# A change to a kernel

A Trainium2 kernel in raw Bass. Each change is traced through the code before it is run; then its result is given, and at the end why.

## The inputs

From the reference program:

~~~python
D_MODEL = 1024
BATCH = 1
SEQ = 256
DEPTH = 2
MIX_WIDTH = D_MODEL
LRU_WIDTH = MIX_WIDTH // 2
LRU_BLOCKS = 8
LRU_BLOCK_DIM = LRU_WIDTH // LRU_BLOCKS
CONV_WIDTH = 4
LRU_C = 8.0
N_HEADS = 8
HEAD_DIM = (MIX_WIDTH - LRU_WIDTH) // N_HEADS
N_KV = 2
Q_PER_KV = N_HEADS // N_KV
NSA_WIDTH = N_HEADS * HEAD_DIM
KV_WIDTH = N_KV * HEAD_DIM
N_BRANCHES = 3
CMP_BLOCK = 32
CMP_STRIDE = 16
SEL_BLOCK = 64
SEL_TOPN = 16
WINDOW = 512
Q_BLOCK = 128
FORCE_BONUS = 1e4
NEG = -1e30
PEER_HEADS = 8
PEER_KEYS = 128
PEER_TOPK = 16
PEER_KEY_DIM = 128
N_EXPERTS = PEER_KEYS * PEER_KEYS
PEER_CHUNK = 512
IN_SPLITS = (LRU_WIDTH, LRU_WIDTH, NSA_WIDTH, KV_WIDTH, KV_WIDTH, KV_WIDTH, KV_WIDTH, KV_WIDTH, KV_WIDTH, N_HEADS * N_BRANCHES)
IN_COLS = sum(IN_SPLITS)
ALPHA = (2 * DEPTH) ** 0.25
BETA = (8 * DEPTH) ** -0.25
LN_EPS = 1e-5
DEPTH_2 = 1
GRID_W = 64
CTX_LEN = 256
EPS = 1e-6
N_MOD = 6
MLA_V = 128
MLA_HEADS = D_MODEL // MLA_V
MLA_NOPE = 128
MLA_ROPE = 64
ROPE_BASE = 10000.0
def setup_inputs(seed=0):
    out = dict(first_inputs(seed))
    for name, value in second_inputs(seed + 1).items():
        if name != "x":
            out[name + "_2"] = value
    return out
def setup_inputs(seed=0):
    import zlib
    import numpy as np
    out = dict(_drawn_inputs(seed))
    spreads = {}
    factors = {'lru_ba': 8.0,
     'lru_bx': 7.646,
     'cmp_pos_k': 7.918,
     'cmpk_b1': 8.0,
     'cmpk_b2': 200.0,
     'cmpv_b1': 3.554,
     'gn_lru_g': 3.535,
     'gn_nsa_g': 3.478,
     'ctx_2': 3.578,
     'norm_mix_g_2': 8.0,
     'mla_q_norm_g_2': 8.0,
     'mla_kv_norm_g_2': 8.0,
     'hg_lb_logits_2': 4.856,
     'hg_norm_g_2': 6.984,
     'norm_ffn_g_2': 16.516,
     'b_router_2': 33.584,
     'b_gate_up_2': 64.0,
     'b_down_2': 200.0,
     'final_norm_g_2': 27.806}
    for name, (base, spread) in spreads.items():
        noise = np.random.default_rng([zlib.crc32(name.encode()), seed]).standard_normal(out[name].shape)
        drawn = base * np.exp(spread * noise) if base else spread * noise
        out[name] = jnp.asarray(drawn.astype(out[name].dtype))
    for name, factor in factors.items():
        out[name] = (out[name] * factor).astype(out[name].dtype)
    return out
~~~

## The kernel

This version passes the check below. Parts that the changes do not touch are left out, as marked.

~~~python
from contextlib import ExitStack
import numpy as np
import concourse.bass as bass
from concourse import mybir
F32 = mybir.dt.float32
BF16 = mybir.dt.bfloat16
F32R = mybir.dt.float32r
U32 = mybir.dt.uint32
I32 = mybir.dt.int32
ALU = mybir.AluOpType
ACT = mybir.ActivationFunctionType
AX = mybir.AxisListType
MUL, ADD, SUB, MAX, MIN, EQ = ALU.mult, ALU.add, ALU.subtract, ALU.max, ALU.min, ALU.is_equal
ALPHA = 4.0 ** 0.25
NSLOT = 3
PIECE = 4096
HALF = PIECE // 2
HELD = 64
# ... lines 19 to 23 left out
FREE = 1 << 20
SLOTS = 64
EXTRA = 15
LEVELS = [64, 32, 16, 8, 4, 2, 1]
# ... lines 28 to 33 left out
NP_COLS = 1939
(Q_NMG, Q_QNG, Q_KVG, Q_LBL, Q_HGN, Q_NFG, Q_BR, Q_WR, Q_FNG) = (
    0, 8, 14, 16, 48, 49, 57, 89, 345)
# ... lines 37 to 47 left out
        self.sem, self.at, self.e, self.n, self.known = sem, at, None, 0, {}
    def begin(self, e):
        self.e, self.n, self.known = e, 0, {}
    def wait_ge(self, sem, n):
        if n > self.known.get(sem, 0):
            self.known[sem] = n
            if self.e is not None:
                self.e.wait_ge(sem, n)
    def settle(self, lag):
        self.wait_ge(self.sem, self.n - lag)
    def mark(self, *key):
        self.at.put(key if len(key) > 1 else key[0], self.sem, self.n)
class Tensor(Engine):
    def one(self, o, l, r, start, stop, tell):
        if self.e is not None:
            i = self.e.matmul(o, l, r, start=start, stop=stop)
            if tell:
                i.then_inc(self.sem, 1)
        self.n += tell
    def mm(self, o, pairs):
        n = len(pairs)
        for i, (l, r) in enumerate(pairs):
            self.one(o, l, r, i == 0, i == n - 1, i == n - 1)
    def tr(self, o, src, ident):
        n = src.shape[0]
        if self.e is not None:
            self.e.transpose(o, src, ident[0:n, 0:n]).then_inc(self.sem, 1)
        self.n += 1
class Scalar(Engine):
    def act(self, o, i, f, bias=None, scale=1.0, acc=None):
        self.settle(0)
        kw = {}
        if bias is not None:
            kw["bias"] = bias
        if acc is not None:
            kw["accum_out"] = acc
        if self.e is not None:
            self.e.activation(o, i, f, scale=scale, **kw).then_inc(self.sem, 1)
        self.n += 1
class Vector(Engine):
    def tt(self, o, a, b, op, lag=0):
        self.settle(lag)
        if self.e is not None:
            self.e.tensor_tensor(o, a, b, op).then_inc(self.sem, 1)
        self.n += 1
    def ts(self, o, a, s1, s2, o1, o2, lag=0):
# ... lines 94 to 99 left out
    def stt(self, o, a, s, b, o1, o2, lag=0):
        self.settle(lag)
        if self.e is not None:
            self.e.scalar_tensor_tensor(out=o, in0=a, scalar=s, in1=b, op0=o1, op1=o2).then_inc(self.sem, 1)
        self.n += 1
    def cp(self, o, i, lag=0):
# ... lines 106 to 114 left out
    def recip(self, o, i, lag=0):
        self.settle(lag)
        if self.e is not None:
            self.e.reciprocal(o, i).then_inc(self.sem, 1)
        self.n += 1
    def memset(self, o, v, lag=0):
# ... lines 121 to 124 left out
    def scan(self, o, a, b, v, o1, o2, lag=0):
# ... lines 126 to 129 left out
    def bn_stats(self, o, i, lag=0):
# ... lines 131 to 134 left out
    def bn_aggr(self, o, i, lag=0):
# ... lines 136 to 139 left out
    def max8(self, o, i, lag=0):
# ... lines 141 to 144 left out
    def find8(self, o, v, i, lag=0):
# ... lines 146 to 149 left out
    def drop8(self, o, v, i, by, lag=0):
# ... lines 151 to 154 left out
    def where(self, o, mask, i, lag=0):
# ... lines 156 to 163 left out
class Slots:
    def __init__(self, bufs, at):
        self.bufs, self.at, self.place = list(bufs), at, {}
        self.restart()
    def restart(self):
        self.n, self.tenant = 0, [None] * len(self.bufs)
    def follow(self, other, first):
        self.n, self.tenant = 0, other.tenant[first:first + len(self.bufs)]
    def take(self, *key):
        i = self.n % len(self.bufs)
        self.n += 1
        before, self.tenant[i], self.place[key] = self.tenant[i], key, i
        return self.bufs[i], self.at["back", before] if before else (None, 0)
    def of(self, *key):
        return self.bufs[self.place[key]] if key in self.place else self.bufs[0]
    def back(self, q, *key):
        self.at.put(("back", key), q.sem, q.n)
class Ring:
    def __init__(self, places, at):
        self.places, self.at, self.place = list(places), at, {}
        self.restart(len(places))
    def restart(self, first):
        self.tenant = [None] * (2 * len(self.places))
# ... lines 187 to 189 left out
    def take(self, cols, *key):
        wide = cols > HALF
        if wide and self.n % 2:
            self.n += 1
        i = self.turns[self.n % len(self.turns)]
        self.n += 1 + wide
        before = [k for k in self.tenant[i:i + 1 + wide] if k]
        self.tenant[i:i + 1 + wide] = [key] * (1 + wide)
        self.place[key] = i
        return i, [self.at["back", k] for k in before]
    def half(self, i):
        return self.places[i // 2][:, i % 2 * HALF:]
    def of(self, *key):
        return self.half(self.place.get(key, 0))
# ... lines 204 to 206 left out
    def back(self, q, *key):
        self.at.put(("back", key), q.sem, q.n)
def bc(ap, axis, n):
    ap = ap.unsqueeze(axis)
    shape = list(ap.shape)
    shape[axis] = n
    return ap.broadcast_to(shape)
def build(nc, d, out):
    with ExitStack() as ctx:
        def sb(name, cols, dt=F32):
            return ctx.enter_context(nc.sbuf_tensor(name, [128, cols], dt))
        def sem(name):
            return ctx.enter_context(nc.semaphore(name))
        at = Marks()
        P = Tensor(sem("pe_steps"), at)
        V = Vector(sem("dve_steps"), at)
        A = Scalar(sem("act_steps"), at)
        G = Vector(sem("pool_steps"), at)
        S = Sync(None, at)
        with nc.sbuf_tensor("ring", [128, NSLOT * PIECE], F32) as ring_t:
# ... lines 227 to 229 left out
        xT_t = sb("xT", 2048)
        cst = sb("cst", NC_COLS)
        pp = sb("pp", NP_COLS)
        mq = sb("mq", 64)
        mod_t = sb("mod", 96)
        sc_t = sb("sc", 256)
        mod = mod_t[:, :].rearrange("p (j v) -> p j v", v=2)
# ... lines 237 to 243 left out
        bank = [ctx.enter_context(nc.psum_tensor(f"bank{i}", [128, 512], F32)) for i in range(8)]
        x3 = xtok[:, :].rearrange("p (t n) -> p t n", t=2)
        xT = xT_t[:, :].rearrange("p (c t) -> p c t", c=8)
        top = [0]
        def ar(cols, dt=F32):
            a = top[0]
            top[0] += (cols + 7) // 8 * 8
            assert top[0] <= ARENA, (top[0], ARENA)
            return arena[:, a:a + cols]
        def ar3(a, b):
            return ar(a * b).rearrange("p (a b) -> p a b", a=a)
        def ar4(a, b, c):
            return ar(a * b * c).rearrange("p (a b c) -> p a b c", a=a, b=b)
        ident = cst[:, C_ID:C_ID + 128]
        ones = cst[:, C_ONE:C_ONE + 128]
        iota = cst[:, C_IOTA:C_IOTA + 128]
        def par(c, n=1):
            return pp[:, c:c + n]
        ring = Ring([ring_t[:, i * PIECE:(i + 1) * PIECE] for i in range(NSLOT)], at)
        s_ring = [sem(f"ring{i}_landed") for i in range(2 * NSLOT)]
        fills = [0] * (2 * NSLOT)
# ... lines 265 to 270 stand in the diff
            i, before = ring.take(cols, *key)
            load_at(i, before, src, cols, *key)
        def load_at(i, before, src, cols, *key):
# ... lines 274 to 276 left out
            S.dma(ring.half(i)[:, 0:cols], src, s_ring[i])
            at.put(("landed", key), s_ring[i], 16 * fills[i])
        def once(dst, src, *key):
            name = "_".join(str(k) for k in key)
# ... lines 281 to 286 left out
        def after_stage(q, *stage):
            for name in "PVAG":
                q.wait_ge(*at[("end", name, *stage)])
# ... lines 290 to 297 left out
        def to_xT_act(tk, bufs, *key):
            for a in (0, 4):
                b = bufs.of("xT", a, tk, *key)
                A.wait_ge(*at[("xT turned", a, tk, *key)])
# ... lines 302 to 312 left out
        def layer_norm_dve(form, z, ln, st, mv, dst, *key):
            for t in range(2):
# ... lines 315 to 320 left out
                V.wait_ge(*at["landed", ln])
# ... lines 322 to 334 left out
        gates = ar3(2, 24)
# ... lines 336 to 365 left out
        def mix_first(q, l, *names):
            if l == 0:
                for k in names:
                    q.wait_ge(*at["landed", (k,)])
# ... lines 370 to 394 left out
        def pe_mod_turn(j):
            b, (s, n) = banks.take("modT", j)
            P.wait_ge(s, n)
            P.wait_ge(*at["mod rows", j])
            P.tr(b[:, 0:128], mod_rows[j % 2], ident)
            P.mark("mod turned", j)
        def pe_mod(j):
# ... lines 402 to 405 left out
            P.wait_ge(*at["landed", ("w_mod", j)])
# ... lines 407 to 414 left out
        def dve_mod_turn(j):
            b = banks.of("modT", j)
            V.wait_ge(*at["mod turned", j])
# ... lines 418 to 420 left out
        def dve_mod(j):
            if j % 6:
                dve_mod_turn(j - 1)
            V.wait_ge(*at["mod", j])
# ... lines 425 to 427 left out
        def act_silu(l):
            if l == 0:
                A.wait_ge(*at["landed", ("mq",)])
# ... lines 431 to 465 left out
        def pe_compress(l, n_):
            b, (s, n) = banks.take("cmp", l, n_)
            P.wait_ge(s, n)
            P.wait_ge(*at["landed", ("cmp_w1", l, n_)])
# ... lines 470 to 503 left out
        def pe_in(l, j, half):
            P.wait_ge(*at["landed", ("w_inA", l, j)])
# ... lines 506 to 514 left out
        def pe_in_half(l, j, tk, half):
            P.wait_ge(*at["landed", ("w_inA", l, j)])
            w = ring.of("w_inA", l, j)[:, 0:PIECE].rearrange("p (c n) -> p c n", c=8)
            ts_ = slice(tk * 128, tk * 128 + 128)
# ... lines 519 to 530 left out
        def pe_tok(l):
            P.wait_ge(*at["landed", ("w_inB", l)])
# ... lines 533 to 556 left out
        def pe_project_out(l, k, tk, yT, *made):
            P.wait_ge(*at[made])
            P.wait_ge(*at["landed", ("w_out", l, k)])
# ... lines 560 to 567 left out
        def pe_mixing(l):
            mix_before(P, l)
            if l == 0:
                banks.restart()
                P.wait_ge(*at["landed", ("xT",)])
# ... lines 573 to 630 left out
            for hf in range(2):
                to_xT_pe(x3, hf, turn_banks, "mix", l)
                P.wait_ge(*at["xT got", 0, "mix", l])
                pe_query(l, 0, 0, hf)
            end_stage(P, "P", "mix", l)
        def dve_softplus(l):
            lam = par(P_LAM, 4)
            V.wait_ge(*at["landed", ("pp", l)])
# ... lines 639 to 654 left out
        def dve_scores(l, i):
# ... lines 656 to 659 left out
            bias = cst[:, C_CB + tk * 120:C_CB + tk * 120 + 120].rearrange("p (h c) -> p h c", h=8) \
                if br == 0 else alibi[:, :, 256 - nk:256]
            V.wait_ge(*at["landed", ("alibi", l)])
            if i >= 2:
                V.wait_ge(*at["s read", l, i - 2])
# ... lines 665 to 750 left out
        def dve_recur(l):
            V.wait_ge(*at["root", l])
# ... lines 753 to 776 left out
        def dve_mixing(l):
# ... lines 778 to 818 left out
            V.wait_ge(*at["lru rms", l])
# ... lines 820 to 833 left out
            V.wait_ge(*at["nsa rms", l])
# ... lines 835 to 848 left out
        def act_turns(l, i):
# ... lines 850 to 853 left out
            for kt in range(nt):
                for h0 in (0, 4):
                    A.wait_ge(*at["p turned", l, i, kt, h0])
# ... lines 857 to 891 left out
        def act_mixing(l):
            mix_before(A, l)
            A.wait_ge(*at["landed", ("pp", l)])
# ... lines 895 to 924 left out
            A.wait_ge(*at["lru sum", l])
# ... lines 926 to 1020 left out
        def pe_stage1(l, c):
            P.wait_ge(*at["landed", ("u", l, c // 2)])
# ... lines 1023 to 1035 left out
        def pe_build(l, n):
# ... lines 1037 to 1039 left out
            P.wait_ge(*at["gates hot", l, n])
# ... lines 1041 to 1043 left out
        def pe_stage2(l, c):
# ... lines 1045 to 1047 left out
            for tk in range(2):
                for dh in range(2):
                    ts_, ds_ = slice(tk * 128, tk * 128 + 128), slice(dh * 512, dh * 512 + 512)
# ... lines 1051 to 1058 left out
        def pe_query(l, j, tk, hf):
            P.wait_ge(*at["landed", ("wq", l, j)])
# ... lines 1061 to 1074 left out
        def pe_peer(l):
# ... lines 1076 to 1114 left out
            else:
                for tk in range(2):
                    to_xT_pe(x3, tk, banks, "peer", l)
                    P.wait_ge(*at["xT got", 0, "peer", l])
# ... lines 1119 to 1172 left out
        def dve_gate(l, n):
# ... lines 1174 to 1177 left out
            first = 32 * q % HELD
# ... lines 1179 to 1206 left out
        def dve_peer(l):
# ... lines 1208 to 1221 left out
            for tk in range(2):
                V.wait_ge(*at["chosen turned", l, tk])
# ... lines 1224 to 1264 left out
        def act_stage1(l, c):
            A.wait_ge(*at["up", l, c])
            if c >= ROUTED:
                A.wait_ge(*at["gates split", l])
# ... lines 1269 to 1272 left out
        def act_split_u(l, c):
            if c not in turn:
                return
            A.wait_ge(*at["landed", ("u", l, c // 2)])
# ... lines 1277 to 1286 left out
        def act_split_v(l, c):
            A.wait_ge(*at["landed", ("vt", l, c // 2)])
# ... lines 1289 to 1356 left out
        def kp_(n):
            a = keep[0]
            keep[0] += n
            assert keep[0] <= 2048
            return xtok[:, a:a + n]
# ... lines 1362 to 1367 stand in the diff
        mark_r = top[0]
        x_rstd = ar(512)
        mark0 = top[0]
        x_sq = [ar3(8, 256) for _ in range(2)]
# ... lines 1372 to 1396 left out
        fb = [ar4(2, 4, 256) for _ in range(2)]
# ... lines 1398 to 1401 left out
        S3 = pp[:, NQ_COLS + 1024:NQ_COLS + 1536].rearrange("p (c v) -> p c v", c=4)
        att = ar3(8, 128)
        Eb = [ar(1024) for _ in range(2)]
        qc = ar3(4, 256)
# ... lines 1406 to 1411 stand in the diff
        SC = 192.0 ** -0.5
        lo64, hi64, all128 = slice(0, 64), slice(64, 128), slice(0, 128)
# ... lines 1414 to 1417 left out
        def q_tasks(hh):
            return [("q", hh, ct) for ct in range(4)]
        def v_tasks(hh):
            return [("v", hh, ct) for ct in range(4)]
        def gate_tasks(hh):
            return [("ga", hh, ct) for ct in range(4)] + [("gb", hh, ct) for ct in range(4)]
# ... lines 1424 to 1426 left out
        def task_src(kind, k):
            if kind == "f":
                hh, r = units[k]
# ... lines 1430 to 1434 left out
        def pe_task(kind, k, ct):
            P.wait_ge(*at["landed", ("w_hg", kind, k)])
# ... lines 1437 to 1448 left out
        def act_task(kind, k, ct):
            b = banks.of(kind, k, ct)
            A.wait_ge(*at["hg", kind, k, ct])
            if kind == "f":
                if k >= 1:
                    A.wait_ge(*at["cum", k - 1])
                if k >= 2:
                    A.wait_ge(*at["unit read", k - 2])
# ... lines 1457 to 1459 left out
            else:
                if kind == "q" and k:
                    A.wait_ge(*at["unit weighed", 1])
                if kind in ("ga", "gb") and k:
                    A.wait_ge(*at["half", 0])
# ... lines 1465 to 1474 left out
        def act_context(i):
            if i == 2:
                after_h(A)
                A.wait_ge(*at["landed", ("ctxT",)])
                A.act(x_sq[1], cT, ACT.Square)
                A.mark("squares", "c")
            if i == 5:
                A.wait_ge(*at["rms sum", "c"])
# ... lines 1483 to 1495 left out
        def dve_context():
            V.wait_ge(*at["landed", ("qq",)])
# ... lines 1498 to 1501 left out
        def pool_context():
            after_h(G)
            G.wait_ge(*at["landed", ("ctxT",)])
            G.wait_ge(*at["c rstd"])
# ... lines 1506 to 1509 left out
        def pe_kv(ct, t0, n_):
            P.wait_ge(*at["landed", ("w_kv",)])
# ... lines 1512 to 1542 left out
        def dve_mixer_first():
            for tk in range(2):
                ts_ = slice(tk * 128, tk * 128 + 128)
                V.wait_ge(*at["rms root", "x", tk])
                V.recip(x_rstd[:, ts_], x_rstd[:, ts_])
                V.wait_ge(*at["xT got", tk, "peer", 1])
# ... lines 1549 to 1551 left out
        def act_mixer_first():
            def root(tk):
                ts_ = slice(tk * 128, tk * 128 + 128)
                A.wait_ge(*at["rms sum", "x", tk])
# ... lines 1556 to 1561 left out
            def shifted(tk):
                ts_ = slice(tk * 128, tk * 128 + 128)
# ... lines 1564 to 1607 left out
        def pe_project(n_ct, n_, ndc, rhs, *key):
            P.wait_ge(*at[("landed", key)])
# ... lines 1610 to 1621 left out
        def pe_qk(i):
            h, tk = i // 2, i % 2
            ts_ = slice(tk * 128, tk * 128 + 128)
# ... lines 1625 to 1649 left out
        def pe_mixer():
# ... lines 1651 to 1658 left out
            P.wait_ge(*at["landed", ("w_kvb",)])
# ... lines 1660 to 1687 left out
            for i in range(16):
# ... lines 1689 to 1695 left out
                for k in range(4):
                    P.tr(b[:, k * 128:k * 128 + 128], pb[i % 3][:, k * 128:k * 128 + 128], ident)
                P.mark("p turned", i)
            pe_av(7)
# ... lines 1700 to 1705 stand in the diff
                fst = r
                halves = [(1, fst), (1, 1 - fst), (0, fst)]
                for i in range(3):
# ... lines 1709 to 1711 left out
                    for c in range(4):
                        P.tr(b[:, c * 128:c * 128 + 128], kd[:, i, c, :], ident)
                    P.mark("kd turned", u, i)
# ... lines 1715 to 1730 left out
                for c0 in (0, 2):
                    b, (s, n) = banks.take("unit o", u, c0)
                    P.wait_ge(s, n)
                    for c in (c0, c0 + 1):
                        for k in range(2):
                            o = (c - c0) * 256 + k * 128
                            P.mm(b[:, o:o + 128],
                                 [(vh[:, k, c * 128:c * 128 + 128], att[:, 2 * c + k, :]),
                                  ((S2 if k == fst else S3)[:, c, :], qc[:, c, k * 128:k * 128 + 128])])
                    P.mark("unit o", u, c0)
                P.mark("unit read", u)
                if r:
# ... lines 1743 to 1776 stand in the diff
            for name in "PVAG":
                q.wait_ge(*at["attended", name])
        def dve_rms(dst, *key):
            V.wait_ge(*at["rms root", *key])
            V.recip(dst, dst)
# ... lines 1782 to 1800 left out
        def level_sides(lv, r):
            w_ = LEVELS[lv]
            f, s = slice(0, w_), slice(w_, 2 * w_)
            return (f, s) if r == 0 else (s, f)
        def dve_weigh_level(u, lv):
            r = units[u][1]
            w_ = LEVELS[lv]
# ... lines 1808 to 1815 left out
        def dve_keep(u, lv):
            r = units[u][1]
            V.wait_ge(*at["landed", ("hmask",)])
# ... lines 1819 to 1825 left out
        def dve_mixer():
            after_stage(V, "peer", 1)
            V.wait_ge(*at["landed", ("qq",)])
# ... lines 1829 to 1868 left out
            for i in range(16):
# ... lines 1870 to 1878 left out
                V.wait_ge(*at["p turned", i])
# ... lines 1880 to 1883 left out
                V.mark("pT", i)
                banks.back(V, "pT", i)
# ... lines 1886 to 1891 stand in the diff
                halves = [(1, fst), (1, 1 - fst), (0, fst)]
                if u:
                    V.wait_ge(*at["unit read", u - 1])
                V.wait_ge(*at["f sigmoid", u])
                for c in range(4):
                    h = 4 * hh + c
# ... lines 1898 to 1916 left out
                if r == 0:
                    V.wait_ge(*at["q silu", hh])
# ... lines 1919 to 1931 left out
                for c in range(4):
                    V.stt(S3[:, c, :], S2[:, c, :], h_sm[:, 16 + c:17 + c], b3[:, c * 128:c * 128 + 128], MUL, ADD)
                banks.back(V, "state 3", u)
                for lv in range(7):
                    if lv < 6:
                        dve_weigh_level(u, lv + 1)
# ... lines 1938 to 1943 stand in the diff
                    o_ps = b[:, :].rearrange("p (c t) -> p c t", c=2)
                    V.wait_ge(*at["unit o", u, c0])
# ... lines 1946 to 1950 left out
                if r:
                    o2 = Eb[0].rearrange("p (c t) -> p c t", c=4)
# ... lines 1953 to 1975 stand in the diff
            A.mark("rms root", *key)
            banks.back(A, "rms", *key)
        def act_project(dsts, f, n_, *key):
            for ct, dst in enumerate(dsts):
                A.wait_ge(*at[("proj", ct, *key)])
                A.act(dst, banks.of("proj", ct, *key)[:, 0:n_], f)
                banks.back(A, "proj", ct, *key)
        def act_exp_p(i):
            c = 4 * i
            A.wait_ge(*at["qk max", i])
            if i >= 3:
                A.wait_ge(*at["p turned", i - 3])
# ... lines 1988 to 1994 left out
        def act_mixer():
            after_stage(A, "peer", 1)
            A.wait_ge(*at["landed", ("qq",)])
# ... lines 1998 to 2028 left out
            for u, (hh, r) in enumerate(units):
                fk, gg = fb[u % 2], fb[(u + 1) % 2]
                if u:
                    A.wait_ge(*at["unit read", u - 1])
# ... lines 2033 to 2051 left out
                for i in range(3):
                    A.wait_ge(*at["kd turned", u, i])
                    A.act(kdT[:, i, :, :], banks.of("kdT", u, i)[:, :].rearrange("p (c k) -> p c k", c=4), ACT.Copy)
# ... lines 2055 to 2058 left out
                        act_task(*in_levels[u][lv // 2])
                    if lv < 5:
                        act_level(u, lv + 2)
# ... lines 2062 to 2067 stand in the diff
                    for c0 in (0, 2):
                        A.wait_ge(*at["read rms", hh, c0])
                        A.act(rs_[:, c0:c0 + 2, :], banks.of("read rms", hh, c0)[:, :].rearrange("p (c t) -> p c t", c=2),
                              ACT.Sqrt, scale=1.0 / 128, bias=eps6)
                        banks.back(A, "read rms", hh, c0)
                    A.mark("read root", hh)
            end_stage(A, "A", "mixer")
        def pool_level(u, lv):
            r = units[u][1]
            w_ = LEVELS[lv]
            C = cum[:, 0, :, :].rearrange("p h t -> p (h t)")
            e3, c3 = [x.rearrange("p (n t) -> p n t", t=2 * w_) for x in (Eb[lv % 2], C)]
# ... lines 2080 to 2088 left out
        def pool_mixer():
# ... lines 2090 to 2092 left out
            for u, (hh, r) in enumerate(units):
                if u:
                    G.wait_ge(*at["unit read", u - 1])
# ... lines 2096 to 2103 left out
        h2k = ar3(2, 1024)
# ... lines 2105 to 2125 left out
        sel = [ar3(2, 256) for _ in range(2)]
        xe = [ar3(8, 256) for _ in range(2)]
        gs_ = [ar3(2, 128) for _ in range(2)]
# ... lines 2129 to 2136 stand in the diff
        top[0] = e_mark
        gx = [ar(512) for _ in range(2)]
        ly = [ar(512) for _ in range(2)]
        sg = [ar(512) for _ in range(2)]
        aT = [ar3(4, 128) for _ in range(2)]
        ye = [ar(512) for _ in range(2)]
        y_sq = gx[0]
        assert h2_end <= top[0] <= ARENA - 3 * PIECE and mixer_end <= ARENA - PIECE
        for i in range(3):
            s_ring += [sem(f"ring{2 * (NSLOT + i) + h}_landed") for h in range(2)]
            ring.places.append(arena[:, ARENA - (i + 1) * PIECE:ARENA - i * PIECE])
# ... lines 2148 to 2154 stand in the diff
                for h in range(2):
                    load(src("w_gu", 2 * v + h), 4096, "w_gu", j, v, h)
        def sp_down(j, src):
            for hf in range(2):
                load(src("w_dn", hf), 4096, "w_dn", j, hf)
        def sp_moe_early():
            i = 2 * NSLOT
            ring.place["w_gu", 0, 0, 0] = i
            ring.tenant[i] = ring.tenant[i + 1] = ("w_gu", 0, 0, 0)
            load_at(i, [], d["w_gu"][0, 0], 4096, "w_gu", 0, 0, 0)
        def sp_moe():
# ... lines 2166 to 2169 left out
            S.wait_ge(*at["half", 1])
# ... lines 2171 to 2211 left out
        def pe_gather(a, n, i, *key):
            ws = slice(a * SLOTS, (a + n) * SLOTS)
            w_ = n * SLOTS
# ... lines 2215 to 2222 left out
        def pe_up(j, i, k, *gathered):
            x = xe[i]
            for v in range(2):
                b, (s, n) = e_banks.take("gate up", j, v)
                P.wait_ge(s, n)
                P.wait_ge(*at["landed", ("b_gu",)])
                P.wait_ge(*at[("xe", *gathered)])
# ... lines 2230 to 2232 left out
                for h in range(2):
                    P.wait_ge(*at["landed", ("w_gu", j, v, h)])
# ... lines 2235 to 2241 left out
        def pe_turn(j):
# ... lines 2243 to 2250 left out
            P.wait_ge(*at["slot gates", j])
# ... lines 2252 to 2254 left out
        def pe_down(j):
# ... lines 2256 to 2258 left out
            for hf in range(2):
                P.wait_ge(*at["landed", ("w_dn", j, hf)])
# ... lines 2261 to 2267 left out
        def pe_scatter(j):
            P.wait_ge(*at["ye", j])
            P.wait_ge(*at["gsT", j])
            for tk in range(2):
                for g in range(2):
                    P.one(e_acc[2 * tk + g][:, :], gsT[j % 3][64 * g:64 * g + 64, tk * 128:tk * 128 + 128],
                          ye[j % 2][64 * g:64 * g + 64, :], False, False, tk == 1 and g == 1)
            P.mark("scattered", j)
        def pe_further(k):
            j = 32 + k
            pe_up(j, k % 2, 0, "further", k)
            if k + 1 < EXTRA:
                pe_gather(0, 1, (k + 1) % 2, "further", k + 1)
# ... lines 2281 to 2291 stand in the diff
            P.wait_ge(*at["diagonals"])
            for g in range(2):
                P.one(b[64 * g:64 * g + 64, :], ones[:, 0:64], diag[:, 0, g * 512:g * 512 + 512], True, True, g == 1)
            P.mark("gate row")
            b, (s, n) = e_banks.take("gate rows")
            P.wait_ge(s, n)
            for tk in range(2):
                P.tr(b[0:32, tk * 128:tk * 128 + 128], gd[:, tk, 0:32], ident)
            P.mark("gate rows")
        def pe_row(r, g):
            b, (s, n) = e_banks.take("row", r, g)
            P.wait_ge(s, n)
            P.mm(b[:, :], [(ones, diag[:, r, g * 512:g * 512 + 512])])
            P.mark("row", r, g)
        def pe_bias(tk, g):
            P.wait_ge(*at["bias scaled"])
            P.wait_ge(*at["gates turned in"])
            P.one(e_acc[2 * tk + g][:, :], gTt[0:32, tk * 128:tk * 128 + 128], bd[0:32, g * 512:g * 512 + 512],
# ... lines 2310 to 2341 stand in the diff
                    pe_up(j, j // 4 % 2, j % 4, *gathered(j))
# ... lines 2343 to 2349 stand in the diff
                        pe_gather(0, 1, 0, "further", 0)
                if j == 1:
# ... lines 2352 to 2366 left out
        def dve_pick(j0, n, i, *key):
            w_ = n * SLOTS
# ... lines 2369 to 2371 left out
        def dve_up(j):
# ... lines 2373 to 2380 left out
            if 2 <= j < 32:
                V.wait_ge(*at["a turned", j - 2])
# ... lines 2383 to 2388 left out
        def dve_turn(j):
            b = e_banks.of("gsT", j)
            V.wait_ge(*at["gates turned", j])
# ... lines 2392 to 2396 left out
        def dve_down(j):
# ... lines 2398 to 2401 left out
            if j == 0:
                V.wait_ge(*at["gate row got"])
# ... lines 2404 to 2440 left out
        def dve_gates():
# ... lines 2442 to 2453 left out
            V.mark("gates")
            for r, v in enumerate((mod[:, 40:48, 0], pp[:, Q_FNG:Q_FNG + 8])):
                for c in range(8):
                    V.ts(diag[:, r, c * 128:c * 128 + 128], ident, v[:, c:c + 1], None, MUL, None, lag=FREE)
            V.mark("diagonals")
        def dve_moe():
            after_stage(V, "mixer")
            V.tt(tri, ident, iota, MUL)
# ... lines 2462 to 2475 stand in the diff
                V.find8(ti[:, tk, :], tv[:, tk, 0:8], lg[:, tk, :], lag=1)
            for tk in range(2):
                V.cp(tf[:, tk, :], ti[:, tk, :], lag=1)
            for k in range(4):
                for tk in range(2):
                    if k == 0:
                        V.ts(mk[:, tk, :], iota[:, 0:32], tf[:, tk, 0:1], None, EQ, None, lag=1)
                    else:
                        V.stt(mk[:, tk, :], iota[:, 0:32], tf[:, tk, k:k + 1], mk[:, tk, :], EQ, ADD, lag=1)
            V.mark("top 4")
# ... lines 2486 to 2499 stand in the diff
                    dve_up(j)
                    if j % 4 == 1 and j < 29:
# ... lines 2502 to 2507 left out
                if j == 1:
                    b = e_banks.of("gate rows")
                    V.wait_ge(*at["gate rows"])
# ... lines 2511 to 2513 left out
                    V.wait_ge(*at["landed", ("b_dn",)])
                    for g in range(2):
                        b = e_banks.of("row", 0, g)
                        V.wait_ge(*at["row", 0, g])
# ... lines 2518 to 2527 left out
            V.wait_ge(*at["norm row got"])
            for tk in range(2):
                V.wait_ge(*at["row squares", tk])
                V.tt(y_sum[:, 4 + tk:5 + tk], y_sum[:, 2 * tk:2 * tk + 1], y_sum[:, 2 * tk + 1:2 * tk + 2], ADD)
                V.mark("row sum", tk)
                V.wait_ge(*at["row root", tk])
                V.recip(y_sum[:, 4 + tk:5 + tk], y_sum[:, 6 + tk:7 + tk])
                for g in range(2):
                    ds_ = slice(g * 512, g * 512 + 512)
                    V.stt(m[:, tk, ds_], e_acc[2 * tk + g][:, :], y_sum[:, 4 + tk:5 + tk], norm_row[:, ds_], MUL, MUL, lag=g)
                V.mark("out ready", tk)
        def act_gather(a, n, i, *key):
            ws = slice(a * SLOTS, (a + n) * SLOTS)
            w_ = n * SLOTS
# ... lines 2542 to 2548 stand in the diff
            A.wait_ge(*at["gate capped", j])
            if 2 <= j < 32:
                A.wait_ge(*at["glu", j - 2])
            A.act(sg[j % 2], gx[j % 2], ACT.Sigmoid, scale=1.702)
            A.mark("sigmoid", j)
        def act_turn(j):
            b = e_banks.of("aT", j)
            A.wait_ge(*at["a turned", j])
            if 2 <= j < 32:
                A.wait_ge(*at["e down", j - 2])
            A.act(aT[j % 2], b[:, :].rearrange("p (k t) -> p k t", k=4), ACT.Copy)
            A.mark("aT", j)
            e_banks.back(A, "aT", j)
        def act_further(k):
            j = 32 + k
            act_up(j)
            if k + 1 < EXTRA:
                act_gather(0, 1, (k + 1) % 2, "further", k + 1)
# ... lines 2567 to 2583 stand in the diff
            A.mark("top exp")
            act_gather(0, 1, 0, 0)
            for j in range(33):
                if j < 32:
                    act_up(j)
                    if j == 0:
                        act_gather(1, 3, 0, "first three")
                        b = e_banks.of("gate row")
                        A.wait_ge(*at["gate row"])
                        A.act(gate_row, b[:, :], ACT.Copy)
                        A.mark("gate row got")
                        e_banks.back(A, "gate row")
                    if j == 1:
                        for g in range(2):
                            b = e_banks.of("row", 1, g)
                            A.wait_ge(*at["row", 1, g])
# ... lines 2600 to 2619 left out
            for tk in range(2):
                A.wait_ge(*at["row sum", tk])
                A.act(y_sum[:, 6 + tk:7 + tk], y_sum[:, 4 + tk:5 + tk], ACT.Sqrt, scale=1.0 / 1024, bias=eps6)
                A.mark("row root", tk)
        def pool_gates(j):
            if 2 <= j < 33:
                G.wait_ge(*at["gates turned", j - 2])
# ... lines 2627 to 2635 left out
        def pool_moe():
            after_stage(G, "mixer")
            G.wait_ge(*at["gates"])
# ... lines 2639 to 2678 left out
        at.counting = False
        block = ctx.enter_context(nc.Block())
        @block.sync
        def _(e):
# ... lines 2683 to 2686 left out
        def _(e):
# ... lines 2688 to 2690 left out
        def _(e):
# ... lines 2692 to 2694 left out
        def _(e):
# ... lines 2696 to 2698 left out
        def _(e):
            G.begin(e)
            pool_program()
def _constants():
# ... lines 2703 to 2714 left out
    for tk in range(2):
# ... lines 2716 to 2731 left out
    for l, w in enumerate(LEVELS):
        same = (i[:, None] // (2 * w)) == (i[None, :] // (2 * w))
        first = (i % (2 * w)) < w
# ... lines 2735 to 2742 left out
def _layout(x):
# ... lines 2744 to 2755 left out
    pp = np.zeros((2, 128, NP_COLS), np.float32)
# ... lines 2757 to 2830 left out
~~~

## The check

Each version is built for the chip and then run in the instruction-level simulator with its race detector on. The run must end, and the outputs must be finite and agree with the reference within bounds. A version can fail by a data race, a semaphore race, a deadlock, NaN or inf, wrong values, a read of memory that it has not written, or a refusal by the build. The simulator fills memory that was never written with NaN and refuses most reads of bytes that still belong to an earlier tile.

## Change 1, to the kernel above

~~~diff
--- before.py
+++ after.py
@@ -265,6 +265,7 @@
         banks = Slots(bank, at)
         route_banks = Slots(bank[0:6], at)
         turn_banks = Slots(bank[6:8], at)
+        out_banks = Slots(bank[1:4], at)
         s_landed = {}
         s_out = sem("out_stored")
         def load(src, cols, *key):
@@ -1362,6 +1363,7 @@
         coef = sc_t[:, 0:24].rearrange("p (k c) -> p k c", k=3)
         lb = kp_(64).rearrange("p (k d h) -> p k d h", k=4, d=2)
         eps6 = cst[:, C_E6:C_E6 + 1]
+        wr = pp[:, Q_WR:Q_WR + 256].rearrange("p (c n) -> p c n", c=8)
         top[0] = 0
         ym = ar3(8, 256)
         hT = ar3(8, 512)
@@ -1406,6 +1408,9 @@
         ob = ar3(4, 256)
         gA = pp[:, NQ_COLS:NQ_COLS + 1024].rearrange("p (c t) -> p c t", c=4)
         gB = kp_(1024).rearrange("p (c t) -> p c t", c=4)
+        wr2 = kp_(256).rearrange("p (c n) -> p c n", c=8)
+        lg_row = kp_(32)
+        f_std = kp_(8)
         h_sm = ar(32)
         mixer_end = max(mixer_end, top[0])
         units = [(0, 0), (0, 1), (1, 0), (1, 1)]
@@ -1700,6 +1705,10 @@
             end_stage_name(P, "P")
             for task in f_tasks(0):
                 pe_task(*task)
+            b, (s, n) = banks.take("lg row")
+            P.wait_ge(s, n)
+            P.mm(b[:, 0:32], [(mod[:, 24 + c, 0:1].broadcast_to([128, 128]), wr[:, c, :]) for c in range(8)])
+            P.mark("lg row")
             for u, (hh, r) in enumerate(units):
                 for task in before_keys[u]:
                     pe_task(*task)
@@ -1743,34 +1752,52 @@
                     for task in in_readout[hh]:
                         pe_task(*task)
                     o2 = Eb[0].rearrange("p (c t) -> p c t", c=4)
+                    if hh:
+                        pe_out_first(0)
                     for c0 in (0, 2):
                         b, (s, n) = banks.take("read rms", hh, c0)
                         P.wait_ge(s, n)
                         P.wait_ge(*at["read squares", hh])
                         P.mm(b[:, :], [(ones, o2[:, c0:c0 + 2, :])])
                         P.mark("read rms", hh, c0)
+            for c in range(1, 8):
+                pe_out_first(c)
+            out_banks.follow(banks, 1)
+            for i in (0, 4, 5, 6, 7):
+                P.wait_ge(*at["back", banks.tenant[i]])
             P.wait_ge(*at["half", 1])
             for c in range(8):
-                j, ct = c // 4, c % 4
-                P.wait_ge(*at["landed", ("w_o2", j)])
-                w = ring.of("w_o2", j)[:, 0:PIECE].rearrange("p (c n) -> p c n", c=8)
-                b, (s, n) = banks.take("proj", ct, "w_o2", j)
+                b, (s, n) = out_banks.take("out second", c)
                 P.wait_ge(s, n)
-                P.mm(b[:, 0:256], [(w[:, dc, ct * 128:ct * 128 + 128], ym[:, dc, :]) for dc in range(8)])
-                P.mark("proj", ct, "w_o2", j)
-                if ct == 3:
-                    ring.back(P, "w_o2", j)
-                if c == 1:
-                    _, (s, n) = banks.take("rms", "f")
-                    P.wait_ge(s, n)
+                pe_out(b[:, 0:256], c, 4)
+                P.mark("out second", c)
+                if c % 4 == 3:
+                    ring.back(P, "w_o2", c // 4)
                 if c:
-                    pe_square_sum(c - 1)
-            pe_square_sum(7)
-            P.mark("rms sum", "f")
+                    pe_stream(c - 1)
+            pe_stream(7)
+            P.mark("router")
             end_stage(P, "P", "mixer")
-        def pe_square_sum(c):
+        def pe_out(o, c, dc0):
+            j, ct = c // 4, c % 4
+            P.wait_ge(*at["landed", ("w_o2", j)])
+            w = ring.of("w_o2", j)[:, 0:PIECE].rearrange("p (c n) -> p c n", c=8)
+            P.mm(o, [(w[:, dc, ct * 128:ct * 128 + 128], ym[:, dc, :]) for dc in range(dc0, dc0 + 4)])
+        def pe_out_first(c):
+            P.wait_ge(*at["half", 0])
+            if c % 2 == 0:
+                b, (s, n) = banks.take("out first", c // 2)
+                P.wait_ge(s, n)
+            pe_out(banks.of("out first", c // 2)[:, c % 2 * 256:c % 2 * 256 + 256], c, 0)
+            P.mark("out first", c)
+        def pe_stream(c):
             P.wait_ge(*at["squared", c])
-            P.one(banks.of("rms", "f")[:, 0:256], ones, f_sq[:, c, :], c == 0, c == 7, c == 7)
+            for tk in range(2):
+                ts_ = slice(tk * 128, tk * 128 + 128)
+                P.tr(bank[4 + 2 * tk + c // 4][:, c % 4 * 128:c % 4 * 128 + 128], xT[:, c, ts_], ident)
+                P.one(bank[0][:, 64 * tk:64 * tk + 32], xT[:, c, ts_], wr2[:, c, :], c == 0 and tk == 0, False, False)
+                P.one(bank[0][:, 64 * tk + 32:64 * tk + 33], f_sq[:, c, ts_], ones[:, 0:1], False, c == 7 and tk == 1,
+                      c == 7 and tk == 1)
         def end_stage_name(q, name):
             q.mark("attended", name)
         def after_attention(q):
@@ -1886,6 +1913,10 @@
             dve_av(7)
             end_stage_name(V, "V")
             after_attention(V)
+            V.tt(wr2, wr, bc(coef[:, 2, :], 2, 32), MUL)
+            V.wait_ge(*at["lg row"])
+            V.tt(lg_row, banks.of("lg row")[:, 0:32], pp[:, Q_BR:Q_BR + 32], ADD)
+            banks.back(V, "lg row")
             for u, (hh, r) in enumerate(units):
                 fk, gg = fb[u % 2], fb[(u + 1) % 2]
                 fst, last = (0, 127) if r == 0 else (1, 0)
@@ -1938,6 +1969,9 @@
                     dve_keep(u, lv)
                 V.mark("att", u)
                 V.mark("unit weighed", u)
+                if r:
+                    V.wait_ge(*at["read gates", hh])
+                    V.stt(gA, gA, par(Q_HGN), gB, MUL, MUL)
                 for c0 in (0, 2):
                     b = banks.of("unit o", u, c0)
                     o3 = ob[:, c0:c0 + 2, :]
@@ -1953,23 +1987,30 @@
                     rs_ = Eb[1].rearrange("p (c t) -> p c t", c=4)
                     V.tt(o2, ob, ob, MUL)
                     V.mark("read squares", hh)
+                    if hh:
+                        dve_add_out_first(0)
                     V.wait_ge(*at["read root", hh])
                     V.recip(rs_, rs_)
                     V.tt(ob, ob, rs_, MUL)
-                    V.stt(ob, ob, par(Q_HGN), gA, MUL, MUL)
-                    V.tt(ob, ob, gB, MUL)
+                    V.tt(ob, ob, gA, MUL)
                     V.tt(ym[:, 4 * hh:4 * hh + 4, :], ym[:, 4 * hh:4 * hh + 4, :], ob, ADD)
                     V.mark("half", hh)
                 V.mark("unit out", u)
-            for j in range(2):
-                for ct in range(4):
-                    c = 4 * j + ct
-                    V.wait_ge(*at["proj", ct, "w_o2", j])
-                    V.stt(xT[:, c, :], banks.of("proj", ct, "w_o2", j)[:, 0:256], mod[:, 16 + c, 0:1], xT[:, c, :], MUL, ADD)
-                    banks.back(V, "proj", ct, "w_o2", j)
-                    V.tt(f_sq[:, c, :], xT[:, c, :], xT[:, c, :], MUL)
-                    V.mark("squared", c)
+            for c in range(1, 8):
+                dve_add_out_first(c)
+            for c in range(8):
+                V.wait_ge(*at["out second", c])
+                V.stt(xT[:, c, :], out_banks.of("out second", c)[:, 0:256], mod[:, 16 + c, 0:1], xT[:, c, :], MUL, ADD)
+                out_banks.back(V, "out second", c)
+                V.tt(f_sq[:, c, :], xT[:, c, :], xT[:, c, :], MUL)
+                V.mark("squared", c)
             end_stage(V, "V", "mixer")
+        def dve_add_out_first(c):
+            V.wait_ge(*at["out first", c])
+            V.stt(xT[:, c, :], banks.of("out first", c // 2)[:, c % 2 * 256:c % 2 * 256 + 256], mod[:, 16 + c, 0:1],
+                  xT[:, c, :], MUL, ADD)
+            if c % 2:
+                banks.back(V, "out first", c // 2)
         def act_rms(dst, n_, cnt, *key):
             A.wait_ge(*at["rms sum", *key])
             A.act(dst, banks.of("rms", *key)[:, 0:n_], ACT.Sqrt, scale=1.0 / cnt, bias=eps6)
@@ -2062,6 +2103,7 @@
                 if r:
                     A.act(gA, gA, ACT.Silu)
                     A.act(gB, gB, ACT.Sigmoid)
+                    A.mark("read gates", hh)
                     for task in in_readout[hh]:
                         act_task(*task)
                     rs_ = Eb[1].rearrange("p (c t) -> p c t", c=4)
@@ -2129,8 +2171,6 @@
         gsT = [ar(256) for _ in range(3)]
         diag = xe[1].rearrange("p (r c) n -> p r (c n)", r=2)
         e_mark = top[0]
-        h2 = ar3(8, 256)
-        f_rstd = ar(256)
         f_sq = ar3(8, 256)
         lg = ar3(2, 32)
         h2_end = top[0]
@@ -2148,7 +2188,6 @@
             fills += [0, 0]
         e_acc = bank[0:4]
         e_banks = Slots(bank[4:8], at)
-        wr = pp[:, Q_WR:Q_WR + 256].rearrange("p (c n) -> p c n", c=8)
         more = {name: sem(f"{name}_more_steps") for name in ("pe", "dve", "act", "pool")}
         def sp_up(j, src):
             for v in range(2):
@@ -2281,11 +2320,10 @@
             pe_turn(j)
             pe_down(j)
             pe_scatter(j)
-        def pe_residual():
-            for tk in range(2):
-                for c in range(8):
-                    P.one(e_acc[2 * tk + c // 4][:, c % 4 * 128:c % 4 * 128 + 128], xT[:, c, tk * 128:tk * 128 + 128], ident,
-                          c % 4 == 0, False, c == 7)
+        def pe_residual(tk):
+            for c in range(8):
+                P.one(e_acc[2 * tk + c // 4][:, c % 4 * 128:c % 4 * 128 + 128], xT[:, c, tk * 128:tk * 128 + 128], ident,
+                      c % 4 == 0, False, c == 7)
         def pe_rows():
             b, (s, n) = e_banks.take("gate row")
             P.wait_ge(s, n)
@@ -2310,32 +2348,18 @@
                   False, True, True)
             P.mark("summed", tk, g)
         def pe_moe():
+            after_stage(P, "mixer")
+            pe_residual(1)
             e_banks.restart()
-            after_stage(P, "mixer")
-            rb = []
-            for tk in range(2):
-                b, (s, n) = e_banks.take("router", tk)
-                P.wait_ge(s, n)
-                rb.append(b)
-            for dc in range(8):
-                P.wait_ge(*at["h2", dc])
-                for tk in range(2):
-                    P.one(rb[tk][:, 0:32], h2[:, dc, tk * 128:tk * 128 + 128], wr[:, dc, :], dc == 0, dc == 7, dc == 7)
-            P.mark("router")
-            for a in range(0, 16, 4):
-                b, (s, n) = e_banks.take("h2k", a)
-                P.wait_ge(s, n)
-                for j in range(a, a + 4):
-                    P.tr(b[:, (j - a) * 128:(j - a) * 128 + 128], h2[:, j % 8, (j // 8) * 128:(j // 8) * 128 + 128], ident)
-                P.mark("h2 turned", a)
-            b, (s, n) = e_banks.take("slots")
-            P.wait_ge(s, n)
+            for i in range(4):
+                e_banks.take("rows", i)
+            b = bank[1]
             P.wait_ge(*at["top 4"])
             P.mm(b[:, 0:32], [(tri, mk[:, 0, :])])
             P.mm(b[:, 32:64], [(ones, mk[:, 0, :]), (tri, mk[:, 1, :])])
             P.mm(b[:, 64:96], [(ones, mk[:, 0, :]), (ones, mk[:, 1, :])])
             P.mark("slots")
-            P.wait_ge(*at["h2 rows"])
+            P.wait_ge(*at["x rows"])
             pe_gather(0, 1, 0, 0)
             for j in range(34):
                 if j < 32:
@@ -2343,7 +2367,8 @@
                     if j == 0:
                         pe_gather(1, 3, 0, "first three")
                         pe_rows()
-                        pe_residual()
+                        P.wait_ge(*at["gates"])
+                        pe_residual(0)
                     if j % 4 == 2 and j < 30:
                         pe_gather(0, 4, (j // 4 + 1) % 2, j // 4 + 1)
                     if j == 31:
@@ -2462,14 +2487,11 @@
             V.red(pidx[:, 0:1], tri, ADD)
             V.ts(tri, iota, pidx[:, 0:1], None, ALU.is_gt, None)
             V.cp(selT[:, 0:32], ident[:, 0:32])
-            dve_rms(f_rstd, "f")
-            for c in range(8):
-                V.tt(f_sq[:, c, :], xT[:, c, :], f_rstd, MUL, lag=c)
-                V.mark("h2 normed", c)
-            V.wait_ge(*at["router"])
-            for tk in range(2):
-                V.tt(lg[:, tk, :], e_banks.of("router", tk)[:, 0:32], pp[:, Q_BR:Q_BR + 32], ADD, lag=FREE)
-                e_banks.back(V, "router", tk)
+            V.wait_ge(*at["rms root", "f"])
+            V.recip(f_std[:, 2:4], f_std[:, 0:2])
+            V.mark("x rstd")
+            for tk in range(2):
+                V.stt(lg[:, tk, :], bank[0][:, 64 * tk:64 * tk + 32], f_std[:, 2 + tk:3 + tk], lg_row, MUL, ADD, lag=tk)
             for tk in range(2):
                 V.max8(tv[:, tk, 0:8], lg[:, tk, :], lag=1)
             for tk in range(2):
@@ -2486,14 +2508,13 @@
             for tk in range(2):
                 V.ts(tv[:, tk, 8:9], tv[:, tk, 0:1], -1.0, None, MUL, None, lag=FREE)
             V.mark("top values")
-            b = e_banks.of("slots")
+            b = bank[1]
             V.wait_ge(*at["slots"])
             V.stt(slot[:, :, 0:32], b[:, 0:64].rearrange("p (t n) -> p t n", t=2), 1.0, mk, ADD, MUL)
             V.ts(slot[:, :, 0:32], slot[:, :, 0:32], -1.0, None, ADD, None)
             dve_pick(0, 4, 0, 0)
             V.mark("picked", "first three")
             V.cp(ne[:, 0, :], b[:, 64:96], lag=FREE)
-            e_banks.back(V, "slots")
             dve_gates()
             for j in range(33):
                 if j < 32:
@@ -2542,7 +2563,9 @@
             for dc in range(0, 8, 2):
                 b = e_banks.of("x", dc, *key)
                 A.wait_ge(*at[("x", dc, *key)])
-                A.act(xe[i][:, dc:dc + 2, ws], b[:, :].rearrange("p (k n) -> p k n", k=2)[:, :, 0:w_], ACT.Copy)
+                for k in range(2):
+                    A.act(xe[i][:, dc + k, ws], b[:, k * 256:k * 256 + w_], ACT.Identity, bias=mod[:, 24 + dc + k, 0:1],
+                          scale=coef[:, 2, dc + k:dc + k + 1])
                 e_banks.back(A, "x", dc, *key)
             A.mark("xe", *key)
         def act_up(j):
@@ -2567,17 +2590,16 @@
             act_turn(j)
         def act_moe():
             after_stage(A, "mixer")
-            act_rms(f_rstd, 256, 1024, "f")
-            for c in range(8):
-                A.wait_ge(*at["h2 normed", c])
-                A.act(h2[:, c, :], f_sq[:, c, :], ACT.Identity, bias=mod[:, 24 + c, 0:1], scale=coef[:, 2, c:c + 1])
-                A.mark("h2", c)
-            for a in range(0, 16, 4):
-                b = e_banks.of("h2k", a)
-                A.wait_ge(*at["h2 turned", a])
-                A.act(h2k[:, a // 8, (a % 8) * 128:(a % 8) * 128 + 512], b[:, :], ACT.Copy)
-                e_banks.back(A, "h2k", a)
-            A.mark("h2 rows")
+            A.wait_ge(*at["router"])
+            A.act(f_std[:, 0:2].rearrange("p (t n) -> p t n", t=2),
+                  bank[0][:, 0:128].rearrange("p (t n) -> p t n", t=2)[:, :, 32:33], ACT.Sqrt, scale=1.0 / 1024, bias=eps6)
+            A.mark("rms root", "f")
+            A.wait_ge(*at["x rstd"])
+            for i in range(4):
+                A.act(h2k[:, i // 2, (i % 2) * 512:(i % 2) * 512 + 512], bank[4 + i][:, :], ACT.Identity,
+                      scale=f_std[:, 2 + i // 2:3 + i // 2])
+                e_banks.back(A, "rows", i)
+            A.mark("x rows")
             A.wait_ge(*at["top values"])
             for tk in range(2):
                 A.act(tv[:, tk, 16:20], tv[:, tk, 0:4], ACT.Exp, bias=tv[:, tk, 8:9], acc=tv[:, tk, 20:21])
~~~

### Trace

1. Hunks in order.
- `out_banks` is `bank[1:4]`.
- `wr` moves up; `wr2`, `lg_row`, `f_std` take 296 columns from `kp_`.
- PE: an "lg row" matmul with a broadcast `mod` column as `lhsT`.
- PE: the output projection splits into "out first" (dc 0..3, `banks`) and "out second" (dc 4..7, `out_banks`); `pe_stream` writes banks 4..7 and bank 0.
- DVE: fills `wr2` and `lg_row`; folds `Q_HGN` and `gB` into `gA`; adds both projection halves into `xT`.
- ACT: marks "read gates".
- `h2` and `f_rstd` go, which moves `f_sq` and `lg` down.
- `pe_residual(tk)`; `pe_moe` drops the router and h2k turns; "slots" goes to `bank[1]`.
- DVE and ACT in the MoE stage read bank 0 and banks 4..7; `act_gather` applies scale and shift.

2. Space in `kp_`. The printed uses are `lb` 64, `gB` 1024 and the new 296, together 1384 against `assert keep[0] <= 2048`. Other `kp_` calls may lie in lines left out, so the total cannot be formed.

3. "lg row". Each matmul contracts 128 partitions of `mod[:, 24 + c, 0]` with `wr[:, c, :]` into [128, 32], giving shift·Wr on every partition. The `lhsT` keeps dim 0 as partitions with step 0 on the free dim; the Trainium skill does not say whether a step-0 stationary operand is refused, so legality stays open. `mod` and `pp` are written in lines left out. DVE reads the bank after `V.wait_ge(*at["lg row"])` and gives it back. `wr2` needs `coef[:, 2, :]`, whose writer is not printed.

4. Bank turns at the end of the mixer, for hh = 1. The takes run "out first 0" at index p, "read rms 1,0" at p+1, "read rms 1,2" at p+2, "out first 1..3" at p+3..p+5, all mod 8. None reuses another's bank. `pe_out_first(1)` writes columns 256..511 of bank p with `start` set. The Trainium skill, "PSUM — Partial Sum Buffer", states that `first_mm` clears bits, not data, so columns 0..255 survive; that group is already complete.

5. Can DVE read bank p while PE writes it? DVE runs `dve_add_out_first(0)` right after `V.mark("read squares", 1)`, waiting only for "out first 0". It reads `bank p[:, 0:256]`.
PE's path from there:
- `P.wait_ge(*at["read squares", hh])`, a mark placed before that DVE read.
- The two read-rms takes wait on the tenants eight takes back, given back before this point in their engines' programs.
- `pe_out_first(1)` waits on "half 0" (long met) and on `w_o2` landing; c is odd, so it takes no bank and waits on no "back".
No wait on PE covers the DVE read of c = 0. "half 1" comes later on DVE, but PE waits on it only after the `range(1, 8)` loop. The read of columns 0..255 and the write of columns 256..511 in bank p, all four quadrants, are unordered.

6. Does the same hold for the later pairs? c = 2: PE takes bank p+3, writes columns 0..255, marks "out first 2", then writes columns 256..511 for c = 3 with no wait. DVE's `dve_add_out_first(2)` waits only on "out first 2" and reads columns 0..255. Nothing puts that read after the c = 3 matmuls on any semaphore, nor before them. The pairs (4,5) and (6,7) repeat this. The same PSUM page states that two engines on one bank × quadrant collide even at disjoint columns, and that guards go by bank, not address. The missing order is a property of the waits, present on every schedule: a PSUM bank conflict, first at bank p.

7. Handover to `out_banks`. `follow(banks, 1)` copies tenants 1..3, so takes c = 0, 1, 2 wait on their backs; banks 0, 4..7 are waited on directly. A back for "out first k" comes at odd c, after both DVE reads. DVE reaches these after "half 1", needing only "read root 1" from ACT, which needs the read-rms matmuls already issued. No cycle forms. For c = 3 the take of bank 1 waits on the back of c = 0, which DVE gives after "out second 0"; c = 7 takes bank 2 after c = 4. PE's `pe_stream(c - 1)` waits on "squared c−1", issued by DVE after "out second c−1", already marked.

8. `pe_stream` in bank 0. Only c = 0, tk = 0 carries `start`, clearing bits over the bank; columns 32, 64..95 and 96 then overwrite at first write and accumulate after. The four column ranges are disjoint. `stop` is set once, on the last matmul, which also increments. Transposes land in bank 4+2tk+c//4: tk 0 in 4 and 5, tk 1 in 6 and 7, matching `h2k[:, i // 2, (i % 2) * 512:]` from `bank[4 + i]`. `wr2` was written by DVE before any "squared" mark.

9. MoE stage banks. `pe_residual(1)` writes banks 2 and 3 after `after_stage(P, "mixer")`, which covers DVE's last "out second" reads. "slots" in bank 1 follows the same wait. ACT reads bank 0 after "router"; DVE reads it after "rms root f", which orders the two. `pe_residual(0)` overwrites banks 0 and 1 after "gates", marked on DVE after the `lg`, `slot` and `ne` reads. Banks 4..7 pass through the "rows" backs before `pe_gather` takes them.

10. Lags. `lg` uses `lag=tk`: tk 0 settles the reciprocal, tk 1 skips only tk 0. `max8` with `lag=1` waits for tk 0's `lg`, then for tk 1's. `ne` with `lag=FREE` is counted in the later mark.

11. Gates. `V.stt(gA, gA, par(Q_HGN), gB, MUL, MUL)` follows "read gates". ACT's rewrite of `gA` for hh = 1 waits on "half 0", after DVE's last `gA` read. The product ob·rs·g·gA·gB is unchanged.

12. Values. logits = rstd·(x·(coef∘Wr)) + shift·Wr + b, equal to the former router. Scale and shift after the gather match the former `h2` for filled slots. Empty slots now hold the shift instead of zero, and their gating lies in lines left out. The new position of `f_sq` relative to mixer buffers cannot be summed from the printed lines.

13. Weighing. Open points are the step-0 `lhsT`, the `kp_` total and `f_sq`'s new place; none is shown to fail. The fault shown is in steps 5 and 6: DVE reads half of an "out first" bank while PE's write of the other half has no order against it, certain in the wait structure and met in the mixer before the MoE stage. The bytes are disjoint, so a pass is possible only if the conflict goes unflagged by bank. The forecast is a data race of the PSUM bank kind.

Verdict before the run: it fails with a data race (chance of passing: 30 in 100).

### Result

The version failed with a data race.

~~~text
PsumBankConflict: PSUM bank conflict (core 0): PE WRITE(bank4) and the earlier DVE READ(bank4) both use PSUM bank 4, partitions 0-31, and nothing orders them: the earlier instruction is DVE instruction #2907 and engine PE is only synchronized with DVE instructions through #2906.
Prior Instruction I-30391 : DVE TensorScalarPtr wait:S[dve_steps]>=2906 out=[dt.float32@xT_set:[[2048, 128], [1, 256]]] in=[dt.float32@bank4_set:[[512, 128], [1, 256]], dt.float32@mod_set+32:[[96, 128], [1, 1]], dt.float32@xT_set:[[2048, 128], [1, 256]]] op0=AluOpType.mult reverse0=False op1=AluOpType.add reverse1=False apply_transpose=False is_tensor_scalar_addr=False is_scalar_tensor_tensor=True is_tensor_tensor_scan=False negate_second_output=False  update:S[dve_steps]++1
Current Instruction I-20564 :  PE Matmult out=[dt.float32@bank4_set+256:[[512, 128], [1, 256]]] in=[dt.float32@arena_set:[[32664, 128], [1, 256]], dt.float32@ring_set+128:[[12288, 128], [1, 128]]] start_tensor_calc=True stop_tensor_calc=False tile_size=(128, 128) tile_position=(0, 0) 
~~~

## Trying a fix

Steps 5 and 6 found it. Instruction #2907 is the `xT` add for c = 0, reading bank4 columns 0..255; the PE Matmult at `bank4_set+256` is c = 1. PE knows DVE only through #2906, the "read squares" mark. Pairs 2/3, 4/5 and 6/7 share the slip, so the repair holds each pair's reads behind its odd mark.

~~~diff
--- before.py
+++ after.py
@@ -2007,5 +2007,5 @@
             end_stage(V, "V", "mixer")
         def dve_add_out_first(c):
-            V.wait_ge(*at["out first", c])
+            V.wait_ge(*at["out first", c | 1])
             V.stt(xT[:, c, :], banks.of("out first", c // 2)[:, c % 2 * 256:c % 2 * 256 + 256], mod[:, 16 + c, 0:1],
                   xT[:, c, :], MUL, ADD)
~~~

Every DVE read of a pair's bank now follows both PE groups, and the next tenant still waits on the odd c's back, so all four pairs close. PE issues the read rms matmuls and c = 1 without needing DVE past "read squares", so no cycle forms. No count or space total moves. What remains is a fault hidden behind this one: the new place of `f_sq`, reuse of the `kp_` columns, or values in empty slots. Chance of passing: 80 in 100.

The patched version passed the check.

The run confirms that `c | 1` orders all four pairs, with no deadlock and no further fault that the check reports; the patched version was not run on a chip. The patch cures the fault. It gives up DVE's c = 0 add while PE has yet to issue c = 1: that add, ahead of the `read root` wait, now waits for a group PE issues after both read rms groups. Calling `dve_add_out_first(0)` after "half 1" would move that wait off this path.

## Why change 1 failed

The Trainium skill, "PSUM — Partial Sum Buffer", gives the rule: two engines on one bank × quadrant collide even at disjoint columns. Before the change each projection group took a bank of its own with `banks.take("proj", ct, "w_o2", j)`, and DVE gave it back after its only read, so no PE write could meet that read. A chip would be harmed when the two overlap: that page reports `PSUM_COLLISION` and wrong read data.

The trace in hindsight. Step 5 decided it, with p = 4. Step 6's later pairs were not reported; the repaired wait covers them too. Steps 2, 3 and 12 rested on left-out lines, as did step 5's claim that the read-rms tenants were already given back; the message shows PE gained no later DVE order there. The patched version keeps the step-0 `lhsT`, the 296 new `kp_` columns, the moved `f_sq` and the shift in empty slots, so the build and simulator accept them; on a chip these are not run.

To carry over. When a change packs two matmul outputs into halves of one PSUM bank, check that every read by another engine is ordered, before or after, against every write into the same bank and quadrant, not only against the write of its own columns. Either the reader waits for the later write or the writer waits for the read.
